# A change to a kernel

A Trainium2 kernel in raw Bass. Each change is traced through the code before it is run; then its result is given, and at the end why.

## The inputs

From the reference program:

~~~python
D_MODEL = 1024
BATCH = 1
SEQ = 128
DEPTH = 2
DEC_BATCH = 1
DEC_SEQ = 256
PAST_LEN = 128
GRID_W = 64
EPS = 1e-6
CONV_CH = 512
CONV_WIDTH = 31
N_Q_HEADS = 8
N_KV_HEADS = 2
Q_PER_KV = N_Q_HEADS // N_KV_HEADS
HEAD_DIM = 128
Q_BLOCK = 128
ROPE_THETA = 10000.0
ATTN_WIDTH = N_Q_HEADS * HEAD_DIM
KV_WIDTH = N_KV_HEADS * HEAD_DIM
IN0_WIDTH = 2 * CONV_CH + ATTN_WIDTH + 2 * KV_WIDTH
OUT0_WIDTH = CONV_CH + ATTN_WIDTH
SPLIT0 = [CONV_CH, 2 * CONV_CH, 2 * CONV_CH + ATTN_WIDTH, 2 * CONV_CH + ATTN_WIDTH + KV_WIDTH]
RET_HEADS = 8
RET_DK = 128
RET_DV = 256
RET_CHUNK = 128
RET_QK_WIDTH = RET_HEADS * RET_DK
RET_V_WIDTH = RET_HEADS * RET_DV
IN1_WIDTH = 2 * RET_QK_WIDTH + 3 * RET_V_WIDTH
SPLIT1 = [RET_QK_WIDTH, 2 * RET_QK_WIDTH, 2 * RET_QK_WIDTH + RET_V_WIDTH, 2 * RET_QK_WIDTH + 2 * RET_V_WIDTH]
N_GROUPS = 4
EXPERTS_PER_GROUP = 4
N_EXPERTS = N_GROUPS * EXPERTS_PER_GROUP
EXPERT_FF = 512
TOP_K = 2
~~~

The reference program's inputs, by name, type and shape:

~~~text
x_prompt: float32 [1, 128, 1024]
x_sample: float32 [1, 256, 1024]
cache_k0: float32 [1, 2, 128, 128]
cache_v0: float32 [1, 2, 128, 128]
state_ret_fwd1: float32 [1, 8, 128, 256]
state_ret_bwd1: float32 [1, 8, 128, 256]
c: float32 [1, 1024]
c_ctx: float32 [1024]
norm_mix_g0: float32 [1024]
mod_w0: float32 [1024, 6144]
mod_b0: float32 [6144]
in_w0: float32 [1024, 2560]
conv_w0: float32 [31, 512]
conv_b0: float32 [512]
conv_norm_g0: float32 [512]
conv_norm_b0: float32 [512]
q_norm_g0: float32 [128]
k_norm_g0: float32 [128]
out_w0: float32 [1536, 1024]
norm_ffn_g0: float32 [1024]
moe_grp_w0: float32 [1024, 4]
moe_grp_b0: float32 [4]
moe_rtr_w0: float32 [4, 1024, 4]
moe_rtr_b0: float32 [4, 4]
moe_w_gate0: float32 [16, 1024, 512]
moe_w_up0: float32 [16, 1024, 512]
moe_w_down0: float32 [16, 512, 1024]
norm_mix_g1: float32 [1024]
mod_w1: float32 [1024, 6144]
mod_b1: float32 [6144]
in_w1: float32 [1024, 8192]
ret_decay_fwd1: float32 [8]
ret_decay_bwd1: float32 [8]
out_w1: float32 [2048, 1024]
norm_ffn_g1: float32 [1024]
moe_grp_w1: float32 [1024, 4]
moe_grp_b1: float32 [4]
moe_rtr_w1: float32 [4, 1024, 4]
moe_rtr_b1: float32 [4, 4]
moe_w_gate1: float32 [16, 1024, 512]
moe_w_up1: float32 [16, 1024, 512]
moe_w_down1: float32 [16, 512, 1024]
final_norm_g: float32 [1024]
~~~

## The kernel

This version passes the check below. Parts that the changes do not touch are left out, as marked.

~~~python
from contextlib import ExitStack
import numpy as np
import concourse.bass as bass
from concourse import mybir
F32 = mybir.dt.float32
I32 = mybir.dt.int32
U32 = mybir.dt.uint32
ALU = mybir.AluOpType
ACT = mybir.ActivationFunctionType
AX = mybir.AxisListType.X
P = 128
D = 1024
KD = D // P
TT = 3
NT = TT * P
# ... lines 16 to 21 left out
TAPS = 31
PAD = TAPS // 2
MODW, MODS = 2048, 4
# ... lines 25 to 29 left out
QH, KH, HD = 8, 2, 128
HQK = QH + KH
QPK = QH // KH
RH, DK, DV = 8, 128, 256
NG, EG, NE = 4, 4, 16
PAIRS = NE // 2
FF = 512
CAP = 64
UNITS = NT // CAP
MORE = 10
DIRECT = PAIRS - 2
# ... lines 41 to 53 left out
def plan_retention():
# ... lines 55 to 67 left out
    e += [("A", 4, 0)] + outs(1, 0, 3) + [("B", 4, 0)] + outs(1, 3, 6) + [("A", 5, 0)] + v[0:1] + [("C", 4, 0)]
    e += v[1:2] + [("B", 5, 0)] + v[2:3] + [("A", 6, 0)] + f[0:1] + [("C", 5, 0)] + f[1:3] + [("B", 6, 0)]
    e += outs(2, 0, 3) + f[3:5] + [("A", 7, 0)] + f[5:6] + outs(2, 3, 6) + [("C", 6, 0)]
    e += [("B", 7, 0)] + [("half", 3, i) for i in range(3)] + [("C", 7, 0)] + outs(3, 0, 6)
# ... lines 72 to 79 stand in the diff
def plan_stream():
    def put(kind, layer, chunks, slots):
        for i, c in enumerate(chunks):
            STREAM.append((kind, layer, c))
            PLACE.append(slots[i % len(slots)])
    first = [("mod", 0, c) for c in range(4)] + [("in", 0, 0), ("in", 0, 1)]
    for c in range(2, 5):
        first += [("in", 0, c)] + [("mod", 0, 3 * c - 2 + i) for i in range(TT) if 3 * c - 2 + i < 12]
    first += [("mod", 1, c) for c in range(12)] + [("out", 0, c) for c in (1, 2, 0)]
    for n, (kind, layer, c) in enumerate(first):
        put(kind, layer, [c], [n % 5])
    put("moe", 0, range(6 * PAIRS), moe_slots(MOE_SLOTS[0]))
    seen = []
    for kind, step, _ in RET:
        key = ("in", 1, step) if kind == "job" else ("out", 1, step) if kind == "out" else None
# ... lines 95 to 101 stand in the diff
USES = [sum(PLACE[j] == PLACE[i] for j in range(i)) for i in range(len(STREAM))]
BEFORE = [max([j for j in range(i) if PLACE[j] == PLACE[i]], default=None) for i in range(len(STREAM))]
JOBS = {}
for _c, _k in ((0, CB), (1, CB), (2, TT), (3, TT), (4, TT)):
    for _t in range(_k):
        JOBS[(0, _c, _t)] = len(JOBS) + 1
for _kind, _s, _t in RET:
    if _kind == "job":
        JOBS[(1, _s, _t)] = len(JOBS) + 1
# ... lines 111 to 119 left out
    if s == 0:
        return FIRST_BANKS[half][t]
    return SECOND_BANKS[t][half] if s == 2 else 4 + 2 * (t % 2) + half
# ... lines 123 to 135 stand in the diff
        def sb(name, shape, dt=F32):
            return ctx.enter_context(nc.sbuf_tensor(name, shape, dt))[:]
        def sem(name):
            return ctx.enter_context(nc.semaphore(name))
        PS = ctx.enter_context(nc.psum_tensor("PS", [P, 8, 512], F32))
        ring = sb("ring", [P, NRING * SLOT])
        x = sb("x", [P, TT, D])
        hT = sb("hT", [P, KD, NT])
        gate_row = sb("gate_row", [P, 2, D])
        C = sb("C", [P, C_ALL])
# ... lines 146 to 161 left out
        def slot(i):
            if i < NRING:
                return ring[:, i * SLOT:(i + 1) * SLOT]
            o = LOW + (i - NRING) * SLOT
            return area[:, o:o + SLOT]
# ... lines 167 to 195 left out
        more = y_ov[:, 256:256 + PAIRS * (UNITS - 1)].rearrange("p (a b) -> p a b", b=UNITS - 1)
# ... lines 197 to 204 left out
        modrow, qk = a0(2, 512), a0(TT, HQK, HD)
# ... lines 206 to 209 left out
        oT = slot(5)[:, 0:QH * NT].rearrange("p (a b) -> p a b", a=QH)
# ... lines 211 to 215 left out
        z = qk.rearrange("p a b c -> p (a b c)")[:, 0:TT * CONV].rearrange("p (a b) -> p a b", a=TT)
        aT = apad.rearrange("p a b -> p (a b)")[:, 0:CB * NT].rearrange("p (a b) -> p a b", a=CB)
        s45 = cutter((ring[:, 4 * SLOT:6 * SLOT], 2 * SLOT))
# ... lines 219 to 224 stand in the diff
        a1 = cutter((area, LOW))
        yr, dec = a1(TT, 2, DV), a1(5, 2 * RH)
        a1(1776 - TT * 2 * DV - 10 * RH)
        sg1.append(a1(2, TT, 512))
        mixT, mix, stout, rtmp = a1(4, NT), a1(TT, DV), a1(2, DV), a1(2, 512)
        qtok = yr.rearrange("p a b c -> p a (b c)")
        smask_v = smask.rearrange("p a b c -> p (a b c)").rearrange("p (a b) -> p a b", a=TT)
        diag_1 = sg1[1].rearrange("p a b c -> p (a b c)")[:, 0:2 * D].rearrange("p (c k j) -> p c k j", c=2, k=KD)
        diags = [diag_0, diag_f, diag_1, diag_f]
        par_loaded, x_loaded, cache_loaded = sem("par_loaded"), [sem(f"x_loaded{t}") for t in range(TT)], sem("cache_loaded")
        ring_loaded = [sem(f"ring_loaded{i}") for i in range(NSLOT)]
        cond_ready, mod_mm, mod_copied, mod_col_mm, mod_ready, gain_ready = map(sem, (
            "cond_ready", "mod_mm", "mod_copied", "mod_col_mm", "mod_ready", "gain_ready"))
        sumsq, rms, xn_ready, xnT_mm, hT_dve, hT_act, x_ready = map(sem, (
            "sumsq", "rms", "xn_ready", "xnT_mm", "hT_dve", "hT_act", "x_ready"))
        diag_ready, gate_mm, gate_copied, proj_mm, out_slot, out_mm, out_add = map(sem, (
            "diag_ready", "gate_mm", "gate_copied", "proj_mm", "out_slot", "out_mm", "out_add"))
        sig_done, glu_done, qk_copied, qk_sq, qk_rms, qk_ready, qkT_mm, qkT_copied = map(sem, (
            "sig_done", "glu_done", "qk_copied", "qk_sq", "qk_rms", "qk_ready", "qkT_mm", "qkT_copied"))
        s_mm, s_max, exp_done, pr_ready, prT_mm, prT_copied, o_mm, o_copied, kv_out = map(sem, (
            "s_mm", "s_max", "exp_done", "pr_ready", "prT_mm", "prT_copied", "o_mm", "o_copied", "kv_out"))
        pad_zero, conv_pool, conv_dve, ln_mm, ln_var, ln_std, z_ready, zT_mm, aT_ready = map(sem, (
            "pad_zero", "conv_pool", "conv_dve", "ln_mm", "ln_var", "ln_std", "z_ready", "zT_mm", "aT_ready"))
        router_part, router_copied = sem("router_part"), sem("router_copied")
        router_mm, route_d, route_e, mem_ready, rank_mm, counts_ready, hback_mm, h_copied = map(sem, (
            "router_mm", "route_d", "route_e", "mem_ready", "rank_mm", "counts_ready", "hback_mm", "h_copied"))
        sel_ready, idx_mm, idx_ready, h_stored, gath_mm, gath_copied, egate_mm, eup_mm, silu_done, hid_ready = map(sem, (
            "sel_ready", "idx_mm", "idx_ready", "h_stored", "gath_mm", "gath_copied", "egate_mm", "eup_mm", "silu_done",
            "hid_ready"))
# ... lines 254 to 259 stand in the diff
        y1_back, y2_back = ([sem(f"y{i}_back{t}") for t in range(TT)] for i in (1, 2))
        expert_free = [sem("gate_free"), sem("up_free"), sem("down_free")]
        ov_pe, ov_act, ov_dve, ov_key, ov_stored = map(sem, ("ov_pe", "ov_act", "ov_dve", "ov_key", "ov_stored"))
        ov_picks = sem("ov_picks")
        dec_ready, mask_exp, mask_ready, job_copied, rope_done, turn_mm, turn_copied = map(sem, (
            "dec_ready", "mask_exp", "mask_ready", "job_copied", "rope_done", "turn_mm", "turn_copied"))
        kd_ready, rA_mm, smask_ready, st1_ready, rB_mm, yr_ready, yr_sq, yr_rms, mix_ready = map(sem, (
            "kd_ready", "rA_mm", "smask_ready", "st1_ready", "rB_mm", "yr_ready", "yr_sq", "yr_rms", "mix_ready"))
        mixT_mm, mixT_copied, stout_ready, state_out = map(sem, ("mixT_mm", "mixT_copied", "stout_ready", "state_out"))
# ... lines 269 to 274 stand in the diff
        def cols(t):
            return slice(t * P, (t + 1) * P)
        def cnd(t):
            return 0 if t == 0 else 1
        def arrived(eng, i):
            eng.wait_ge(ring_loaded[PLACE[i]], 16 * (USES[i] + 1))
        def wslot(i):
            kind, _, c = STREAM[i]
            wide = kind == "out" or (kind == "moe" and c % 6 >= 4)
            return slot(PLACE[i]).rearrange("p (k n) -> p k n", n=MODW if kind == "mod" else D if wide else 512)
        def released(eng, i):
# ... lines 286 to 288 left out
            elif kind == "in":
                eng.wait_ge(proj_mm, JOBS[(l, c, CB - 1 if l == 0 and c < 2 else TT - 1)])
# ... lines 291 to 293 left out
            elif kind == "out":
                eng.wait_ge(out_mm, 6 + OUT_NO[("out", c, 5)])
# ... lines 296 to 299 left out
        def _(sp):
            def fill(i, src):
                sp.dma_start(slot(PLACE[i]), src).then_inc(ring_loaded[PLACE[i]], 16)
            def free(i):
                if BEFORE[i] is not None:
                    released(sp, BEFORE[i])
            def expert(l, c):
                return (w_gate, w_up, w_down)[c % 6 // 2][l][c // 6 * 2 + c % 2]
            def kept(l, k):
                if l == 0 and k == 5:
                    sp.wait_ge(out_slot, 2)
                elif l == 0 and k > 5:
# ... lines 312 to 317 stand in the diff
                elif l == 1 and k == 6:
                    sp.wait_ge(rA_mm, 3 * RH)
                    sp.wait_ge(smask_ready, RH)
                    sp.wait_ge(kd_ready, RH)
                elif l == 1 and k > 4:
                    sp.wait_ge(rB_mm, TT * RH)
                    sp.wait_ge(yr_sq, RH)
            sp.dma_start(V[:, :], par).then_inc(par_loaded, 16)
            sp.dma_start(C[:, :], cst).then_inc(par_loaded, 16)
            for i, (kind, l, c) in enumerate(STREAM):
                if i == 2:
                    for t in range(TT):
                        sp.dma_start(x[:, t, :], x_in[t * P:(t + 1) * P, :]).then_inc(x_loaded[t], 16)
                if kind != "moe":
                    free(i)
                    if kind == "mod":
                        src = mod_w[l][c]
                    elif kind == "in":
# ... lines 336 to 341 stand in the diff
                        kept(l, PLACE[i])
                    free(i)
                    fill(i, expert(l, c))
            sp.wait_ge(expert_free[2], 2 * PAIRS - 1)
            sp.dma_start(fg, fgain).then_inc(fg_loaded, 16)
            for t in range(TT):
                sp.wait_ge(y_ready, t + 1)
                sp.dma_start(y_out[t * P:(t + 1) * P, :], h[:, t, :]).then_inc(y_stored, 16)
            sp.wait_ge(y_stored, 16 * TT)
        @block.tensor
        def _(pe):
            def modulation(l, chunks):
# ... lines 354 to 360 left out
                for c in chunks:
                    g, part = 3 * l + c // MODS, c % MODS
# ... lines 363 to 376 left out
            def norm_turn(s):
# ... lines 378 to 381 left out
                if s:
                    pe.wait_ge(hT_dve, TT * s + 4)
                    pe.wait_ge(hT_act, TT * s + 4)
            def turn_tile(s, t):
                pe.wait_ge(xn_ready, TT * s + t + 1)
                for half in range(2):
                    if t == 2 and s:
                        pe.wait_ge(hT_act if half and s != 2 else hT_dve, TT * s + 2)
# ... lines 390 to 400 left out
            def project(lhs, rhs, out, order=range(KD), first=False):
                for n, k in enumerate(order):
                    if first:
                        pe.wait_ge(hT_dve if k < 4 else hT_act, k % 4 + 1)
# ... lines 405 to 410 left out
            for c in range(2):
                i = INDEX[("in", 0, c)]
                arrived(pe, i)
                for b in range(CB):
                    project(lambda k: wslot(i)[:, k, b * P:(b + 1) * P], lambda k: hT[:, k, :], PS[:, GLU_BANK[c][b], 0:NT],
                            (0, 4, 1, 5, 2, 6, 3, 7), c == 0 and b == 0).then_inc(proj_mm, 1)
            for n in range(3 * TT):
# ... lines 418 to 423 left out
                project(lambda k: hT[:, k, cols(n % TT)], lambda k: wslot(i)[:, k, :], PS[:, n % 3, :]).then_inc(proj_mm, 1)
# ... lines 425 to 493 left out
            def out0(n):
                i = INDEX[("out", 0, (1, 2, 0)[n])]
                arrived(pe, i)
                for t in range(TT):
                    if n == 2:
                        pe.wait_ge(aT_ready, t + 1)
                    for half in range(2):
                        for k in range(4):
                            lhs = aT[:, k, cols(t)] if n == 2 else oT[:, 4 * n + k, cols(t)]
# ... lines 503 to 517 left out
            def experts(l):
# ... lines 519 to 621 left out
                def pair(p):
                    g, direct = base + p, p >= DIRECT
                    a, b, c, _, e = unit_counts(l, p)
# ... lines 625 to 696 left out
            def out1(j, part, ks):
                i, t, half = INDEX[("out", 1, j)], part // 2, part % 2
                for k in ks:
# ... lines 700 to 716 stand in the diff
                        if b == 1:
                            turn_tile(2, 2)
                        elif b == 0:
                            pe.wait_ge(x_ready, 2 * TT)
                        pe.wait_ge(hT_dve, 2 * TT + 2 + b)
                        pe.wait_ge(hT_act, 2 * TT + 2 + b)
                    project(lambda k: hT[:, k, cols(b)], lambda k: wslot(i)[:, k, :], PS[:, n % 3, :]).then_inc(proj_mm, 1)
                elif kind == "out":
                    arrived(pe, INDEX[("out", 1, a)])
# ... lines 726 to 737 stand in the diff
                elif kind == "gate":
                    gate_rows(2, [3, 4, 5, 6])
# ... lines 740 to 746 stand in the diff
                            need(pe, turn_copied, 6 * a + 2 * t + j - 1 if t else 0)
                            for i in range(4):
                                mm = pe.transpose(PS[:, 3 + j, i * P:(i + 1) * P], src[:, t, i * P:(i + 1) * P], ident)
                            mm.then_inc(turn_mm, 1)
                elif kind == "A":
                    v = v1[a // 2 % 2]
                    o = (a % 2) * DV
                    pe.wait_ge(turn_copied, 6 * (a // 4 + 1))
                    need(pe, yr_ready, TT * a)
                    for t in range(TT):
                        mm = pe.matmul(PS[:, 3, cols(t)], k1T[:, a % 4, cols(t)], q1T[:, a % 4, cols(t)],
# ... lines 758 to 764 stand in the diff
                        if i % 2:
                            mm.then_inc(rA_mm, 1)
                elif kind == "B":
                    v = v1[a // 2 % 2]
                    o = (a % 2) * DV
                    pe.wait_ge(smask_ready, a + 1)
                    need(pe, mixT_copied, 2 * a)
                    pe.wait_ge(st1_ready, a + 1)
                    pe.wait_ge(stout_ready, a + 1)
                    for t in range(TT):
# ... lines 775 to 783 left out
                        mm.then_inc(rB_mm, 1)
                elif kind == "C":
                    pe.wait_ge(mix_ready, a + 1)
# ... lines 787 to 794 left out
        def _(act):
            def mod_copies(l, chunks):
                for c in chunks:
                    if c % MODS == MODS - 1:
# ... lines 799 to 801 left out
                        act.activation(modrow[:, g % 2, :], PS[:, MOD_BANK[l] + g % 3 % 2, :], ACT.Copy).then_inc(mod_copied, 1)
            def preload(func):
                act.activation(stat[:, 62:63], eps, func)
            def norm_stats(s, t):
# ... lines 806 to 813 left out
                act.activation(stat[:, 4 + t:5 + t], stat[:, t:t + 1], ACT.Sqrt, bias=eps, scale=1.0 / D).then_inc(rms, 1)
            def norm_evac(s, t):
# ... lines 816 to 822 left out
                a.then_inc(hT_act, 1)
# ... lines 824 to 831 left out
            def first_evac():
# ... lines 833 to 835 left out
                for i in range(4):
                    k, c = 4 + i, slice(i * P, (i + 1) * P)
                    act.activation(hT[:, k, 0:P], PS[:, b[0], c], ACT.Identity, bias=modc[:, 0, k, 0:1],
                                   scale=gain[:, 0, k, 0:1])
                    act.activation(hT[:, k, P:NT].rearrange("p (a b) -> p a b", a=2), PS[:, b[1]:b[2] + 1, c],
                                   ACT.Identity, bias=modc[:, 0, k, 1:2], scale=gain[:, 0, k, 1:2]).then_inc(hT_act, 1)
            def gate_copies(s, banks):
                for i in range(4):
                    act.wait_ge(gate_mm, 4 * s + i + 1)
                    act.activation(gate_row[:, i // 2, (i % 2) * 512:(i % 2) * 512 + 512],
                                   PS[:, banks[i % len(banks)], :], ACT.Copy).then_inc(gate_copied, 1)
# ... lines 847 to 849 left out
            act.activation(cond[:, :, 0:2], V[:, V_COND:V_COND + 16].rearrange("p (k c) -> p k c", c=2),
                           ACT.Silu).then_inc(cond_ready, 1)
# ... lines 852 to 863 left out
            def head_rms(n):
                heads = 4 if n < 2 * TT else KH
                act.wait_ge(qk_sq, n + 1)
                act.activation(stat[:, 16 + 4 * (n % 2):16 + 4 * (n % 2) + heads],
                               stat[:, 24 + 4 * (n % 2):24 + 4 * (n % 2) + heads], ACT.Sqrt, bias=eps,
                               scale=1.0 / HD).then_inc(qk_rms, 1)
# ... lines 870 to 906 left out
            for u in range(TT * QH + 3):
                if u < TT * QH:
# ... lines 909 to 911 left out
                    act.activation(pr[:, u % 3, 0:n], PS[:, 3 + u % 2, 0:n], ACT.Exp, bias=stat[:, 46 + u % 2:47 + u % 2],
                                   scale=HD ** -0.5, accum_out=stat[:, 48 + u % 2:49 + u % 2]).then_inc(exp_done, 1)
# ... lines 914 to 935 left out
            def experts(l):
# ... lines 937 to 960 left out
                def unit(p, a, b, at, stored, n, bound):
# ... lines 962 to 968 left out
                    act.activation(sgate, PS[:, 0, :], ACT.Silu).then_inc(ov_act, 1)
# ... lines 970 to 972 left out
                    act.activation(hidT.rearrange("p a b -> p (a b)"), PS[:, 4, :], ACT.Copy).then_inc(ov_act, 1)
# ... lines 974 to 981 left out
                def scale_back(t):
                    act.wait_ge(y1_back[t], 16 * (l + 1))
                    act.activation(y1[l][t], y1[l][t], ACT.Identity, scale=there[:, 0, t:t + 1]).then_inc(y1_scaled, 1)
                def pair(p):
                    g, direct = base + p, p >= DIRECT
                    a, b, c, o, _ = unit_counts(l, p)
# ... lines 988 to 994 left out
                    act.activation(sgate, PS[:, 0, :], ACT.Silu).then_inc(silu_done, 1)
# ... lines 996 to 1001 left out
                    if direct:
                        act.wait_ge(selT_mm, d + 1)
                        act.activation(selT.rearrange("p a b -> p (a b)"), PS[:, 7, 0:NT], ACT.Copy).then_inc(selT_copied, 1)
                    act.wait_ge(hidT_mm, g + 1)
                    act.activation(hidT.rearrange("p a b -> p (a b)"), PS[:, 4, :], ACT.Copy).then_inc(hidT_copied, 1)
# ... lines 1007 to 1011 left out
                    else:
                        need(act, pair_stored, 16 * (DIRECT * l + p))
                        for half in range(2):
                            act.wait_ge(down_mm, 2 * g + half + 1)
                            act.activation(ysb[:, half * 512:half * 512 + 512], PS[:, 5 + half, :],
                                           ACT.Copy).then_inc(y_copied, 1)
# ... lines 1018 to 1045 left out
                for p in range(PAIRS):
                    pair(p)
            experts(0)
            norm(2)
# ... lines 1050 to 1055 stand in the diff
            act.wait_ge(dec_ready, 2)
            lgam = dec[:, 4, :]
            for d in range(2):
                for h0, pc in ((0, (0, 1)[d]), (1, (2, 3)[d])):
                    act.activation(dec[:, h0, d * RH:(d + 1) * RH], lgam[:, d * RH:(d + 1) * RH], ACT.Exp,
                                   scale=C[:, C_POS + pc:C_POS + pc + 1])
            act.activation(dec[:, 2, :], lgam, ACT.Exp, scale=float(P)).then_inc(dec_ready, 1)
            for a in range(RH):
                for d in range(2):
                    o = (C_DF, C_DB)[d]
                    i = act.activation(masks[:, a, d, :], C[:, o:o + P], ACT.Exp, scale=lgam[:, d * RH + a:d * RH + a + 1])
# ... lines 1067 to 1073 stand in the diff
                        act.wait_ge(gate_mm, 12)
                    if a[0] == "q":
                        need(act, mix_ready, 4 * part)
                        if part == 0:
                            act.wait_ge(gate_copied, 8)
                    dst = {"q": qtok, "k": ktok, "v": v1[part % 2]}.get(a[0])
                    if a[0] in "fb":
                        dst = sg1[part % 2][:, "fb".index(a[0]), :, :]
                        need(act, mix_ready, 2 * (part - 1))
                    if a[0] == "v":
# ... lines 1084 to 1091 stand in the diff
                    for t in range(TT):
# ... lines 1093 to 1099 stand in the diff
                    act.activation(stout.rearrange("p a b -> p (a b)"), PS[:, 4, :], ACT.Copy).then_inc(stout_ready, 1)
                    act.wait_ge(stout_ready, a + 1)
                    for d in range(2):
                        act.dma_start(st_out[d][a], stout[:, d, :]).then_inc(state_out, 16)
                elif kind == "B":
# ... lines 1105 to 1114 left out
                    act.activation(stat[:, 24:30], stat[:, 16:22], ACT.Sqrt, bias=eps, scale=1.0 / DV).then_inc(yr_rms, 1)
                elif kind == "C":
# ... lines 1117 to 1125 left out
                    act.activation(mixT[:, o:o + 2, cols(2)], PS[:, 7, 0:2 * P].rearrange("p (a b) -> p a b", a=2),
                                   ACT.Copy).then_inc(mixT_copied, 1)
# ... lines 1128 to 1136 left out
        def _(pool):
# ... lines 1138 to 1177 left out
                i = pool.tensor_tensor(masks[:, a, :, :], masks[:, a, :, :],
                                       C[:, C_MF:C_MF + 2 * P].rearrange("p (a b) -> p a b", a=2), ALU.mult)
                i.then_inc(mask_ready, 1)
# ... lines 1181 to 1193 stand in the diff
        def _(dve):
            links = [0]
            def mark(ins):
# ... lines 1197 to 1201 left out
            def mod_columns(l, n, a, b, sites):
# ... lines 1203 to 1210 left out
                for s in sites:
                    scale = KD * (1 + 3 * (s % 2))
# ... lines 1213 to 1227 left out
            def norm(s, ahead=0):
                l, shift = s // 2, 24 * (s % 2)
                def evac(t):
# ... lines 1231 to 1235 left out
                    i.then_inc(hT_dve, 1)
# ... lines 1237 to 1242 left out
            def first_norm():
# ... lines 1244 to 1248 left out
                for k in range(4):
                    c = slice(k * P, (k + 1) * P)
                    dve.tensor_scalar(hT[:, k, 0:P], PS[:, b[0], c], gain[:, 0, k, 0:1], modc[:, 0, k, 0:1], ALU.mult, ALU.add)
                    dve.tensor_scalar(hT[:, k, P:NT].rearrange("p (a b) -> p a b", a=2), PS[:, b[1]:b[2] + 1, c],
                                      gain[:, 0, k, 1:2], modc[:, 0, k, 1:2], ALU.mult, ALU.add).then_inc(hT_dve, 1)
# ... lines 1254 to 1259 left out
            def rope(a, b, src, heads, t):
                cos = C[:, C_COS + P * (t - 1):C_COS + P * t].unsqueeze(1).to_broadcast([P, heads, P])
                sin = C[:, C_SIN + P * (t - 1):C_SIN + P * t].rearrange("p (x y j) -> p x y j", x=2, y=2)
                dve.tensor_tensor(a, src, cos, ALU.mult)
                for x in range(2):
                    s4 = src[:, :, 64 * x:64 * x + 64].rearrange("p h (y j) -> p h y j", y=2)
                    b4 = b[:, :, 64 * x:64 * x + 64].rearrange("p h (y j) -> p h y j", y=2)
                    for y in range(2):
                        i = dve.tensor_tensor(b4[:, :, y, :], s4[:, :, 1 - y, :],
                                              sin[:, x, y, :].unsqueeze(1).to_broadcast([P, heads, 32]), ALU.mult)
                link(i)
                return dve.tensor_tensor(src, a, b, ALU.add)
# ... lines 1272 to 1274 left out
            for b in range(CB):
                dve.wait_ge(sig_done, b + 1)
                dve.wait_ge(proj_mm, JOBS[(0, 0, b)])
# ... lines 1278 to 1281 left out
            last = [None] * 3
# ... lines 1283 to 1324 left out
            first, block2 = taps[early:], [(2, j) for j in range(TAPS)]
# ... lines 1326 to 1353 left out
            for i in range(6):
# ... lines 1355 to 1357 left out
                part = tm[:, (i % 5) * 512:(i % 5) * 512 + 512]
# ... lines 1359 to 1364 left out
            def experts(l):
# ... lines 1366 to 1473 left out
                def pair(p):
                    g, direct, last = base + p, p >= DIRECT, p == PAIRS - 1
                    a, b, c, _, e = unit_counts(l, p)
# ... lines 1477 to 1551 left out
                    with dve.Else():
# ... lines 1553 to 1561 left out
                        need(dve, ov_picks, e)
                        dve.sem_inc(ov_picks, UNITS)
                        need(dve, ov_key, e)
                        dve.sem_inc(ov_key, UNITS)
                    if direct and not last:
                        dve.wait_ge(x_added, 6 * d + 6)
                    dve.nop()
                for p in range(PAIRS):
# ... lines 1570 to 1589 stand in the diff
                    dve.wait_ge(out_mm, 6 + OUT_NO[ev])
                    if OUT_NO[ev] == 1:
                        dve.wait_ge(gate_copied, 12)
                    need(dve, rope_done, ROPED[ev])
                    dve.tensor_tensor(rtmp[:, 0, :], PS[:, UNTIL[ev] % 3, :], gate_row[:, cnd(t), s],
                                      ALU.mult).then_inc(out_add, 1)
                    dve.wait_ge(out_add, OUT_NO[ev])
                    i = dve.tensor_tensor(x[:, t, s], x[:, t, s], rtmp[:, 0, :], ALU.add)
# ... lines 1598 to 1619 left out
                elif kind == "B":
                    need(dve, mix_ready, a)
                    for t in range(TT):
                        own, state = ((6, None), (7, 3), (4, 5))[t]
                        dve.wait_ge(rB_mm, TT * a + t + 1)
# ... lines 1625 to 1634 left out
                elif kind == "C":
# ... lines 1636 to 1638 left out
                    dve.wait_ge(job_copied, COPY_NO[("job", f"b{a // 2}", 2)])
# ... lines 1640 to 1645 left out
                    dve.tensor_tensor(mix, yr[:, :, 0, :], yr[:, :, 1, :], ALU.add).then_inc(mix_ready, 1)
# ... lines 1647 to 1710 left out
        return nc.dram_tensor(name, v.shape, _mybir.dt.from_np(v.dtype), kind="ExternalInput").ap()
# ... lines 1712 to 1732 left out
~~~

## The check

Each version is built for the chip and then run in the instruction-level simulator with its race detector on. The run must end, and the outputs must be finite and agree with the reference within bounds. A version can fail by a data race, a semaphore race, a deadlock, NaN or inf, wrong values, a read of memory that it has not written, or a refusal by the build. The simulator fills memory that was never written with NaN and refuses most reads of bytes that still belong to an earlier tile.

## Change 1, to the kernel above

~~~diff
--- before.py
+++ after.py
@@ -72,8 +72,10 @@
     return e
 RET = plan_retention()
 STREAM, PLACE = [], []
-MOE_SLOTS = ((2, 3, 6, 7, 4, 0, 5, 1), (4, 3, 6, 1, 0, 5, 7, 2))
+MOE_SLOTS = ((2, 3, 6, 7, 4, 0, 5, 1), (4, 6, 2, 3, 0, 5, 7, 1))
 LANDING = 6 * DIRECT - 2
+TERMS, SUMS = 1, 2
+HALF = 256
 def moe_slots(order):
     n = len(order)
     return [order[(c if c < LANDING + n else c + 1) % n] for c in range(6 * PAIRS)]
@@ -95,7 +97,7 @@
         if key and key not in seen:
             seen.append(key)
     for n, (kind, layer, c) in enumerate(seen):
-        put(kind, layer, [c], [(3, 0, 1, 2)[n % 4]])
+        put(kind, layer, [c], [TERMS if n == len(seen) - 1 else (3, 0)[n % 2]])
     put("moe", 1, range(6 * PAIRS), moe_slots(MOE_SLOTS[1]))
 plan_stream()
 INDEX = {key: i for i, key in enumerate(STREAM)}
@@ -123,13 +125,25 @@
 def unit_counts(l, p):
     n, d = (UNITS - 1) * (PAIRS * l + p), (UNITS - 1) * (2 * l + max(p - DIRECT, 0))
     return [n * STEPS[0][i] + d * (STEPS[1][i] - STEPS[0][i]) for i in range(3)] + [n - d, UNITS * (PAIRS * l + p)]
-SHARED = [e for e in RET if e[0] in ("job", "out")]
-ROPES = [e for e in SHARED if e[0] == "job" and e[1][0] in "qk" and e[2] > 0]
+PLAIN = ("q0",)
+STEPS1 = [st for kind, st, t in RET if kind == "job" and t == 0 and st not in PLAIN]
+PAIR_NO = {st: n for n, st in enumerate(STEPS1)}
+def bank_uses(ev):
+    kind, st, t = ev
+    if kind == "job" and st in PAIR_NO and t:
+        return [("prod", st, 0), ("prod", st, 1)] if t == 1 else [("prod", st, 2)]
+    return [ev] if kind in ("job", "out") else []
+JOB_EVENTS = [e for e in RET if e[0] == "job"]
+OUT_EVENTS = [e for e in RET if e[0] == "out"]
+SHARED = [use for e in RET for use in bank_uses(e)]
+ROPES = [e for e in JOB_EVENTS if e[1][0] in "qk" and e[2] > 0]
 UNTIL = {e: n for n, e in enumerate(SHARED)}
-COPY_NO = {e: n + 1 for n, e in enumerate([e for e in SHARED if e[0] == "job"])}
-OUT_NO = {e: n + 1 for n, e in enumerate([e for e in SHARED if e[0] == "out"])}
+COPIED = [e for e in JOB_EVENTS if e[2] == 0 or e[1] in PLAIN or (e[1][0] in "fb" and e[2] == 2)]
+COPY_NO = {e: n + 1 for n, e in enumerate(COPIED)}
+OUT_NO = {e: n + 1 for n, e in enumerate(OUT_EVENTS)}
 ROPE_NO = {e: n + 1 for n, e in enumerate(ROPES)}
-ROPED = {e: sum(r in RET[:RET.index(e)] for r in ROPES) for e in SHARED}
+ROPED = {e: sum(r in RET[:RET.index(e)] for r in ROPES) for e in OUT_EVENTS}
+LAST_JOB = JOBS[(1,) + JOB_EVENTS[-1][1:]]
 def backbone_kernel(nc, x_in, cst, par, fgain, cache_k, cache_v, st_in, mod_w, in_w, out_w, w_gate,
                     w_up, w_down, y_out, new_k, new_v, st_out):
     with ExitStack() as ctx:
@@ -219,6 +233,9 @@
         sg1, v1 = [s45(2, TT, 512)], [s45(TT, 512)]
         k1T, q1T = s45(4, NT), s45(4, NT)
         s6, s7 = cutter((slot(6), SLOT)), cutter((slot(7), SLOT))
+        term = slot(TERMS).rearrange("p (a k n) -> p a k n", a=4, k=4)
+        hsum = slot(SUMS)[:, 0:4 * 512].rearrange("p (a k n) -> p a k n", a=4, k=4)
+        products = slot(SUMS)[:, 4 * 512:5 * 512]
         masks, ktok, kd = s6(RH, 2, P), s6(TT, 512), s6(4, P)
         v1.append(s7(TT, 512))
         st0, st1, smask = s7(2, 2, DV), s7(2, DV), s7(2, TT, P)
@@ -254,6 +271,8 @@
         hidT_mm, hidT_copied, down_mm, y_copied, pair_stored, rows_ready, y1_scaled = map(sem, (
             "hidT_mm", "hidT_copied", "down_mm", "y_copied", "pair_stored", "rows_ready", "y1_scaled"))
         early_ready = sem("early_ready")
+        hsum_ready, term_ready, prod_mm, sums_done = map(sem, ("hsum_ready", "term_ready", "prod_mm", "sums_done"))
+        prod_copied = sem("prod_copied")
         yd_filled, combined, selw_ready, selT_mm, selT_copied, y_gated, scat_mm, x_added = map(sem, (
             "yd_filled", "combined", "selw_ready", "selT_mm", "selT_copied", "y_gated", "scat_mm", "x_added"))
         g_loaded = [sem("g_loaded0"), sem("g_loaded1")]
@@ -269,6 +288,11 @@
         st_loaded = [sem("st_loaded0"), sem("st_loaded1")]
         y_ready, y_stored, fg_loaded = sem("y_ready"), sem("y_stored"), sem("fg_loaded")
         dve_chain, pool_chain = sem("dve_chain"), sem("pool_chain")
+        def target(step):
+            part = int(step[1])
+            dst = sg1[part % 2][:, "fb".index(step[0]), :, :] if step[0] in "fb" else {
+                "q": qtok, "k": ktok, "v": v1[part % 2]}[step[0]]
+            return dst.rearrange("p a b -> p (a b)")
         def need(eng, s, value):
             if not isinstance(value, int) or value > 0:
                 eng.wait_ge(s, value)
@@ -312,6 +336,9 @@
                     sp.wait_ge(o_mm, 2 * TT)
                     sp.wait_ge(kv_out, 64)
                     sp.wait_ge(conv_pool, 1)
+                elif l == 1 and k == SUMS:
+                    sp.wait_ge(proj_mm, LAST_JOB)
+                    sp.wait_ge(sums_done, 6 * len(STEPS1) - 4)
                 elif l == 1 and k == 4:
                     sp.wait_ge(mix_ready, 6)
                     sp.wait_ge(rB_mm, TT * 6)
@@ -336,6 +363,8 @@
                         src = in_w[l][c if l == 0 else STEP_CHUNK[c[0]] + int(c[1])]
                     else:
                         src = out_w[l][c]
+                    if PLACE[i] == TERMS and l == 1 and kind == "out":
+                        sp.wait_ge(proj_mm, LAST_JOB)
                     fill(i, src)
                 else:
                     if c < NSLOT:
@@ -700,17 +729,48 @@
                     mm = pe.matmul(PS[:, UNTIL[("out", j, part)] % 3, :], mixT[:, k, cols(t)],
                                    wslot(i)[:, k, half * 512:half * 512 + 512], start=k == 0, stop=k == 3)
                 return mm
+            def bank_free(n):
+                if n >= 3:
+                    kind, st, t = SHARED[n - 3]
+                    if kind == "job":
+                        pe.wait_ge(job_copied, COPY_NO[SHARED[n - 3]])
+                    elif kind == "out":
+                        pe.wait_ge(out_add, OUT_NO[SHARED[n - 3]])
+                    elif t == 0:
+                        pe.wait_ge(prod_copied, 2 * PAIR_NO[st] + 2)
+                    else:
+                        pe.wait_ge(sums_done, 6 * PAIR_NO[st] + 3 * t)
+            def product(n, j, lhs, rhs):
+                for k in range(4):
+                    mm = pe.matmul(PS[:, n % 3, j * HALF:(j + 1) * HALF], lhs(k), rhs(k), start=k == 0, stop=k == 3)
+                return mm
             for ev in RET:
                 kind, a, b = ev
-                if kind in ("job", "out"):
+                if ev in UNTIL:
                     n = UNTIL[ev]
-                    if n >= 3:
-                        before = SHARED[n - 3]
-                        if before[0] == "job":
-                            pe.wait_ge(job_copied, COPY_NO[before])
-                        else:
-                            pe.wait_ge(out_add, OUT_NO[before])
-                if kind == "job":
+                    bank_free(n)
+                if kind == "job" and ev not in UNTIL:
+                    w, m = wslot(INDEX[("in", 1, a)]), PAIR_NO[a]
+                    first, second, third = (UNTIL[("prod", a, i)] for i in range(3))
+                    if b == 1:
+                        bank_free(first)
+                        product(first, 0, lambda k: hT[:, k, cols(1)], lambda k: w[:, k, 0:HALF])
+                        product(first, 1, lambda k: hT[:, 4 + k, cols(1)], lambda k: w[:, 4 + k, 0:HALF]).then_inc(prod_mm, 1)
+                        bank_free(second)
+                        if m == 0:
+                            pe.wait_ge(hsum_ready, 4)
+                        product(second, 0, lambda k: hsum[:, 3, k, :], lambda k: w[:, 4 + k, HALF:2 * HALF])
+                        pe.wait_ge(term_ready, 4 * m + 3)
+                        pe.wait_ge(prod_copied, 2 * m + 1)
+                        product(first, 0, lambda k: hsum[:, 2, k, :], lambda k: term[:, 2, k, :]).then_inc(proj_mm, 1)
+                    else:
+                        pe.wait_ge(term_ready, 4 * m + 4)
+                        product(second, 1, lambda k: hT[:, 4 + k, cols(2)], lambda k: term[:, 3, k, :]).then_inc(prod_mm, 1)
+                        bank_free(third)
+                        for j in range(2):
+                            mm = product(third, j, lambda k: hsum[:, j, k, :], lambda k: term[:, j, k, :])
+                        mm.then_inc(proj_mm, 1)
+                elif kind == "job":
                     i = INDEX[("in", 1, a)]
                     arrived(pe, i)
                     if a == "q0":
@@ -726,12 +786,7 @@
                     pe.wait_ge(mixT_copied, 2 * (2 * a + 2))
                     out1(a, b, range(2 if ("half", a, b) in RET else 0, 4)).then_inc(out_mm, 1)
                 elif kind == "half":
-                    n = UNTIL[("out", a, b)]
-                    before = SHARED[n - 3]
-                    if before[0] == "job":
-                        pe.wait_ge(job_copied, COPY_NO[before])
-                    else:
-                        pe.wait_ge(out_add, OUT_NO[before])
+                    bank_free(UNTIL[("out", a, b)])
                     arrived(pe, INDEX[("out", 1, a)])
                     pe.wait_ge(mixT_copied, 2 * (2 * a + 1))
                     out1(a, b, range(2))
@@ -740,7 +795,7 @@
                 elif kind == "turn":
                     if a == 0:
                         pe.wait_ge(gate_copied, 12)
-                    pe.wait_ge(job_copied, COPY_NO[("job", f"k{a}", 2)])
+                    pe.wait_ge(job_copied, COPY_NO[("job", f"k{a}", 0)])
                     pe.wait_ge(rope_done, ROPE_NO[("job", f"k{a}", 2)])
                     for t in range(TT):
                         for j, src in enumerate((qtok, ktok)):
@@ -758,7 +813,8 @@
                                        start=True, stop=True)
                     mm.then_inc(rA_mm, 1)
                     pe.wait_ge(kd_ready, a + 1)
-                    pe.wait_ge(job_copied, COPY_NO[("job", f"v{a // 2}", 2)])
+                    pe.wait_ge(job_copied, COPY_NO[("job", f"v{a // 2}", 0)])
+                    pe.wait_ge(sums_done, 6 * PAIR_NO[f"v{a // 2}"] + 6)
                     for i, t in enumerate((0, 0, 1, 2)):
                         mm = pe.matmul(PS[:, 4 + i // 2, (i % 2) * DV:(i % 2 + 1) * DV], kd[:, i, :], v[:, t, o:o + DV],
                                        start=True, stop=True)
@@ -1050,6 +1106,22 @@
             def load_state(a):
                 for d in range(2):
                     act.dma_start(st0[:, a % 2, d, :], st_in[d][a]).then_inc(st_loaded[a % 2], 16)
+            def copy_products(a):
+                n, part = PAIR_NO[a], int(a[1])
+                if a[0] == "q":
+                    need(act, mix_ready, 4 * part)
+                elif a[0] == "k":
+                    need(act, kd_ready, 4 * part)
+                elif a[0] == "v":
+                    need(act, rB_mm, TT * 2 * (part - 1))
+                else:
+                    need(act, mix_ready, 2 * (part - 1))
+                act.wait_ge(prod_mm, 2 * n + 1)
+                need(act, sums_done, 6 * n - 4)
+                act.activation(products, PS[:, UNTIL[("prod", a, 0)] % 3, :], ACT.Copy).then_inc(prod_copied, 1)
+                act.wait_ge(proj_mm, JOBS[(1, a, 1)])
+                act.activation(target(a)[:, 1024 + HALF:1536], PS[:, UNTIL[("prod", a, 0)] % 3, 0:HALF],
+                               ACT.Copy).then_inc(prod_copied, 1)
             load_state(0)
             load_state(1)
             act.activation(dec[:, 4, :], V[:, V_DEC:V_DEC + 16], ACT.Exp).then_inc(dec_ready, 1)
@@ -1067,7 +1139,13 @@
                 i.then_inc(mask_exp, 1)
             for ev in RET:
                 kind, a, b = ev
-                if kind == "job":
+                if kind == "job" and a in PAIR_NO and b == 1:
+                    copy_products(a)
+                elif kind == "job" and ev in COPY_NO and ev not in UNTIL:
+                    g = sg1[int(a[1]) % 2][:, "fb".index(a[0]), 1:TT, :]
+                    act.wait_ge(sums_done, 6 * PAIR_NO[a] + 6)
+                    act.activation(g, g, ACT.Silu).then_inc(job_copied, 1)
+                elif kind == "job" and ev in COPY_NO:
                     act.wait_ge(proj_mm, JOBS[(1, a, b)])
                     bank, part = UNTIL[ev] % 3, int(a[1])
                     if a == "f1" and b == 0:
@@ -1084,8 +1162,8 @@
                         need(act, rB_mm, TT * 2 * (part - 1))
                     if a[0] == "k":
                         need(act, kd_ready, 4 * part)
-                    act.activation(dst[:, b, :], PS[:, bank, :], ACT.Silu if a[0] in "fb" else ACT.Copy,
-                                   scale=DK ** -0.5 if a[0] == "k" else 1.0).then_inc(job_copied, 1)
+                    act.activation(dst[:, b, :], PS[:, bank, :],
+                                   ACT.Silu if a[0] in "fb" else ACT.Copy).then_inc(job_copied, 1)
                 elif kind == "gate":
                     gate_copies(2, [3, 4, 5, 6])
                 elif kind == "turn":
@@ -1093,7 +1171,7 @@
                         for j, dst in enumerate((q1T, k1T)):
                             act.wait_ge(turn_mm, 6 * a + 2 * t + j + 1)
                             act.activation(dst[:, :, cols(t)], PS[:, 3 + j, :].rearrange("p (a b) -> p a b", a=4),
-                                           ACT.Copy).then_inc(turn_copied, 1)
+                                           ACT.Copy, scale=DK ** -0.5 if j else 1.0).then_inc(turn_copied, 1)
                 elif kind == "A":
                     act.wait_ge(rA_mm, 3 * a + 2)
                     need(act, state_out, 32 * a)
@@ -1181,13 +1259,13 @@
             pool.wait_ge(dec_ready, 3)
             for a in range(RH):
                 step = f"k{a // 4}"
-                pool.wait_ge(job_copied, COPY_NO[("job", step, 2)])
+                pool.wait_ge(job_copied, COPY_NO[("job", step, 0)])
                 pool.wait_ge(rope_done, ROPE_NO[("job", step, 2)])
                 need(pool, rA_mm, 3 * a)
                 for i, (t, d) in enumerate(((0, 0), (0, 1), (1, 0), (2, 1))):
                     o = (a % 4) * P
                     w = pool.tensor_scalar(kd[:, i, :], ktok[:, t, o:o + P], dec[:, 1, d * RH + a:d * RH + a + 1],
-                                           None, ALU.mult)
+                                           DK ** -0.5, ALU.mult, ALU.mult)
                 w.then_inc(kd_ready, 1)
             experts(1)
         @block.vector
@@ -1570,20 +1648,74 @@
                     pair(p)
             experts(0)
             norm(2)
+            dve.wait_ge(hT_dve, 2 * TT + 4)
+            dve.wait_ge(hT_act, 2 * TT + 4)
+            a11, a12 = hT[:, 0:4, cols(1)], hT[:, 4:8, cols(1)]
+            a21, a22 = hT[:, 0:4, cols(2)], hT[:, 4:8, cols(2)]
+            dve.tensor_tensor(hsum[:, 0], a21, a22, ALU.add).then_inc(hsum_ready, 1)
+            dve.tensor_tensor(hsum[:, 1], a11, a21, ALU.subtract).then_inc(hsum_ready, 1)
+            dve.wait_ge(hsum_ready, 1)
+            dve.tensor_tensor(hsum[:, 2], hsum[:, 0], a11, ALU.subtract).then_inc(hsum_ready, 1)
+            dve.wait_ge(hsum_ready, 3)
+            dve.tensor_tensor(hsum[:, 3], a12, hsum[:, 2], ALU.subtract).then_inc(hsum_ready, 1)
             gate_diag(2)
             dve.wait_ge(dec_ready, 1)
             dve.tensor_scalar(dec[:, 4, :], dec[:, 4, :], -1.0, None, ALU.mult).then_inc(dec_ready, 1)
             dve.wait_ge(dec_ready, 3)
+            def roped(ev):
+                _, a, b = ev
+                src = (qtok if a[0] == "q" else ktok)[:, b, :].rearrange("p (a b) -> p a b", a=4)
+                need(dve, rope_done, ROPE_NO[ev] - 1)
+                rope(rtmp[:, 0, :].rearrange("p (a b) -> p a b", a=4), rtmp[:, 1, :].rearrange("p (a b) -> p a b", a=4),
+                     src, 4, b).then_inc(rope_done, 1)
+            def pair_sums(a, b):
+                m = PAIR_NO[a]
+                if b == 0:
+                    i = INDEX[("in", 1, a)]
+                    w = wslot(i)
+                    arrived(dve, i)
+                    if m:
+                        dve.wait_ge(proj_mm, JOBS[(1, STEPS1[m - 1], 2)])
+                    low, high = w[:, 0:4, :], w[:, 4:8, :]
+                    for j, (u, v) in enumerate(((low[:, :, HALF:], low[:, :, 0:HALF]), (high[:, :, HALF:], low[:, :, HALF:]),
+                                                (high[:, :, HALF:], term[:, 0]), (high[:, :, 0:HALF], term[:, 2]))):
+                        if j > 1:
+                            dve.wait_ge(term_ready, 4 * m + (1, 3)[j - 2])
+                        dve.tensor_tensor(term[:, j], u, v, ALU.subtract).then_inc(term_ready, 1)
+                    return
+                dst = target(a)
+                middle, last = dst[:, 512 + HALF:1024 + HALF], dst[:, 1024 + HALF:1536]
+                if b == 1:
+                    dve.wait_ge(prod_copied, 2 * m + 1)
+                    dve.tensor_tensor(dst[:, 512:512 + HALF], products[:, 0:HALF], products[:, HALF:],
+                                      ALU.add).then_inc(sums_done, 1)
+                    return
+                second, third = (PS[:, UNTIL[("prod", a, i)] % 3, :] for i in (1, 2))
+                dve.wait_ge(prod_copied, 2 * m + 2)
+                dve.tensor_tensor(last, last, products[:, 0:HALF], ALU.add).then_inc(sums_done, 1)
+                dve.wait_ge(prod_mm, 2 * m + 2)
+                dve.wait_ge(sums_done, 6 * m + 2)
+                dve.tensor_tensor(middle.rearrange("p (a b) -> p a b", a=2), last.unsqueeze(1).to_broadcast([P, 2, HALF]),
+                                  second.rearrange("p (a b) -> p a b", a=2), ALU.add).then_inc(sums_done, 1)
+                dve.wait_ge(proj_mm, JOBS[(1, a, 2)])
+                dve.wait_ge(sums_done, 6 * m + 3)
+                dve.tensor_tensor(last, last, third[:, 0:HALF], ALU.add).then_inc(sums_done, 1)
+                dve.tensor_tensor(middle, middle, third, ALU.add).then_inc(sums_done, 1)
+                dve.wait_ge(sums_done, 6 * m + 4)
+                dve.tensor_tensor(last, last, third[:, HALF:], ALU.add).then_inc(sums_done, 1)
             order = [e for e in RET if e != ("C", 6, 0)]
             order.insert(order.index(("out", 2, 3)), ("C", 6, 0))
             for ev in order:
                 kind, a, b = ev
-                if kind == "job" and a[0] in "qk" and b:
-                    src = (qtok if a[0] == "q" else ktok)[:, b, :].rearrange("p (a b) -> p a b", a=4)
+                if kind == "job" and a in PAIR_NO:
+                    pair_sums(a, b)
+                    if a[0] in "qk" and b == 2:
+                        dve.wait_ge(sums_done, 6 * PAIR_NO[a] + 6)
+                        roped(("job", a, 1))
+                        roped(ev)
+                elif kind == "job" and b and a[0] in "qk":
                     dve.wait_ge(job_copied, COPY_NO[ev])
-                    need(dve, rope_done, ROPE_NO[ev] - 1)
-                    rope(rtmp[:, 0, :].rearrange("p (a b) -> p a b", a=4), rtmp[:, 1, :].rearrange("p (a b) -> p a b", a=4),
-                         src, 4, b).then_inc(rope_done, 1)
+                    roped(ev)
                 elif kind == "out":
                     t, half = b // 2, b % 2
                     s = slice(half * 512, half * 512 + 512)
~~~

### Trace

1. Hunks in order.
- `MOE_SLOTS[1]` reordered; `TERMS, SUMS = 1, 2` and `HALF = 256` added.
- Layer-1 "in"/"out" chunks move to slots 3 and 0 alternately, the last to slot 1.
- `bank_uses`, `SHARED`, `COPY_NO`, `ROPED`, `LAST_JOB`: recount of the PSUM banks 0-2 and of copies. Every step but q0 replaces tiles 1 and 2 by three bank uses.
- Views `term` (slot 1), `hsum` and `products` (slot 2); five semaphores; `target`.
- SP: `kept` for slot 2, and a wait before filling slot 1.
- PE: `bank_free`, `product`, the seven-product branch, waits in turn and A.
- ACT: `copy_products`, the in-place Silu, and the k scale moved to the turn copy. Pool: the same scale in `kd`.
- DVE: `hsum`, `pair_sums`, `roped`.

2. Algebra. Take A rows as tiles 1 and 2, and B as low/high k by left/right columns. `hsum` 0..3 are S1=a21+a22, S3=a11-a21, S2=S1-a11, S4=a12-S2. `term` 0..3 are T1=B12-B11, T3=B22-B12, T2=B22-T1, and B21-T2 (= -T4). The products are A11B11=P1, A12B21=P2, S4B22=P3, S2T2=P6, A22(-T4)=-P4, S1T1=P5, S3T3=P7. DVE forms P1+P2 at 512:768 (C11). `last` becomes P6+P1=U2. `middle` (768:1280) becomes U2+[P3,-P4], then +[P5,P7]. `last` becomes U2+P5+P7. So C12=U2+P3+P5, C21=U2-P4+P7 and C22=U2+P5+P7, all as the seven-product scheme demands. The values are right.

3. Shapes. `term` is 4·4·256=4096 words and an "in" slot is 8·512=4096. `hsum` is 4·4·128=2048 words, followed by `products` of 512, so slot 2 holds both. `middle` is 512 wide and matches `second` and `third`. Each DVE instruction here has at most one PSUM input, which the Trainium skill's PSUM page requires (a second would read as zeros).

4. Accumulation flags. P1 and P2 share one bank, each with `start=k == 0`. Does P2's start damage P1? P1's group is already complete; the PSUM page says that start clears bits over the bank and not data, so P1 stays readable. P6 restarts columns 0:256 only after `prod_copied` 2m+1. In the second bank P3 is complete before -P4 starts. Nothing is lost.

5. `hsum` inputs. DVE waits `hT_dve` and `hT_act` at 2·3+4=10. `first_norm` raises `hT_dve` by 4 and each later site by 3, so after site 2 it is 4+3+3=10. PE turns the third tile inside q0's tile 1, whose bank uses 0..2 take no `bank_free` wait, so DVE's wait cannot block it. S2 waits for one increment (S1), S4 for three; both are closed.

6. Slots 1 and 2 before their first write. Both held layer-0 expert weights. PE read those before the site-2 transposes that DVE has just waited behind, and layer 1 loads no stream chunk into slot 2 until moe 1. Slot 1 gets only the last out chunk, behind `proj_mm` at `LAST_JOB`, which follows every read of `term`. Slot 2's first moe-1 fill waits that and `sums_done` 6·len-4 = 6(m+1)-4 = 6m+2 for the last m, which is exactly the last sum reading `products`. Closed.

7. Semaphores for m=0. `term_ready` 1..4: the third write waits 1, the fourth waits 3, PE's P6 waits 3 and -P4 waits 4. `prod_mm`: 1 after P2, 2 after -P4. `prod_copied`: 1 after P1/P2, 2 after P6. `sums_done`: C11=1, U2=2, middle=3 (waits 2), last=4 (waits 3), middle=5, last=6 (waits 4). For m=1 the first term write waits for the previous step's tile-2 `proj_mm`, and the `products` overwrite waits `sums_done` 6·1-4=2. The last step behaves likewise.

8. Is a weight slot refilled while DVE still subtracts from it? Release of an "in" chunk waits tile 2's `proj_mm`; that follows PE's `term_ready` 4m+4, which counts all four reads. Closed.

9. Bank release. "prod" 0 frees at `prod_copied` 2m+2, "prod" 1 at `sums_done` 6m+3, "prod" 2 at 6m+6; each is the final reader. P6 rewrites its bank after ACT's first copy completed. Could a bank use between tile 1 and tile 2 reach second+3 and stall for ever? In the printed tail only A, B or C events sit between those tiles (`v[1:2]`, B5, `v[2:3]`; `f[3:5]`, A7, `f[5:6]`), which take no shared bank.

10. Consumers. A waits `job_copied` for v tile 0 and `sums_done` +6. f/b: ACT's Silu on tiles 1:3 waits +6 and its increment is the count that C waits for. `COPIED` lists events in ACT's program order. k: the scale leaves `ktok`, enters `k1T` through `scale=... if j` and `kd` through the second mult; rope is linear, so the scale appears once in each. Turn and Pool wait tile 0's copy plus the rope of tile 2, and that rope follows tile 1's rope and all six sums.

11. Rope timing. Both ropes now run at tile 2's event, while `ROPED` of an out counts a tile-1 rope from its RET position. An out between tile 1 and tile 2 of q1 or k1 would make DVE wait on itself. The lines placing q1 and k1 are left out; the printed part of RET shows no such place.

12. Two streaming slots. Chunk n needs chunk n-2 finished. In the tail: v3, f3, out 2, b3, out 3. out 2 follows v3, b3 follows `f[1:3]`, and out 3 has slot 1 with all jobs ahead of it. SP's `LAST_JOB` wait precedes the "half" events' need. No cycle; earlier RET lines are left out.

13. MoE order. `LANDING`=34, so chunks 42 onward skip `order[2]`, which stays free after chunk 34. That slot was 6 in both layers and is now 2 in layer 1. If the landing buffer is fixed at slot 6, layer 1 fills it again at chunk 41. The landing buffer's definition is left out, so this cannot be decided here; it remains the largest doubt.

14. Weighing. The arithmetic, counts, bank releases and slot reuse all close on printed lines. The riskiest new access is P6 over P1's bank, closed by `pe.wait_ge(prod_copied, 2 * m + 1)`. Remaining risk lies in unprinted lines: the landing slot and the rope placement. The forecast is a pass.

Verdict before the run: it passes the check (chance of passing: 66 in 100).

### Result

The version passed the check. It also gave the right result on a Trainium2 chip.

## Why change 1 passed

A near version deadlocked:

~~~text
DeadlockException: Deadlock detected!
simulate(): machine quiescent with 25 timeline(s) still parked — deadlock:
  core 0 I-10767: parked on SemWait { wait: SyncWait { sync_type: semaphore, id: 123, ant_name: Some("hT_dve"), wait_mode: sem_ge_imm, wait_value: Some(12), wait_reg: None }, receive_overhead_ns: 11 }
  core 0 I-223: parked on SemWait { wait: SyncWait { sync_type: semaphore, id: 129, ant_name: Some("proj_mm"), wait_mode: sem_ge_imm, wait_value: Some(23), wait_reg: None }, receive_overhead_ns: 0 }
[cut]
~~~

From that version to this one (the hunks that bear on the fault; 10 others are left out):

~~~diff
--- before.py
+++ after.py
@@ -1647,6 +1649,6 @@
             experts(0)
             norm(2)
-            dve.wait_ge(hT_dve, 3 * TT + 4 - 1)
-            dve.wait_ge(hT_act, 3 * TT + 4 - 1)
+            dve.wait_ge(hT_dve, 2 * TT + 4)
+            dve.wait_ge(hT_act, 2 * TT + 4)
             a11, a12 = hT[:, 0:4, cols(1)], hT[:, 4:8, cols(1)]
             a21, a22 = hT[:, 0:4, cols(2)], hT[:, 4:8, cols(2)]
~~~

The break that the near version shows is in the new gate ahead of the `hsum` sums. It must follow the last write of `hT` by site 2 (counting from 0) without asking for increments that the same engine makes later. `dve.wait_ge(hT_dve, 2 * TT + 4)` asks for 10: `first_norm` gives 4, and sites 1 and 2 give 3 each. PE's wait for q0's tile 2, `2 * TT + 2 + b`, is also 10.

The near version asked for `3 * TT + 4 - 1`, which is 12, and its message shows a wait parked on `hT_dve` at 12. Site 3's increments come later on the same DVE queue, so 12 could never be reached. The rule is from the code: a queue cannot pass a wait that only its own later work can meet. Without `hsum`, PE could not get past `pe.wait_ge(hsum_ready, 4)` as the passing version has it; the near version's PE lines are not printed. Layer 0 has 17 jobs, so the parked `proj_mm` 23 is the sixth job of layer 1, likely a release or reader behind that stall; the message does not name its engine.

The 10 other hunks between the two versions are not printed, and the shown message says nothing of them. In the passing version P6 overwrites P1 only after `pe.wait_ge(prod_copied, 2 * m + 1)`, and each bank is freed at its last reader's count.

The trace in hindsight. The forecast was right. Step 5 decided it: 2·3+4=10, matched against 4+3+3. Recounted: the 17 layer-0 jobs, the seven-product identities of step 2, `sums_done` 1 to 6, the release counts 2m+2, 6m+3 and 6m+6, and slot 6 at chunk 41. Steps 11, 12 and 13 rested partly on left-out lines (the head of RET, the landing buffer), and said so; step 5 also assumes that q0 is first in RET. The pass answers those doubts for this schedule: no rope wait blocked on itself, the two streaming slots did not lock, and the new `MOE_SLOTS` order caused no failure. Step 14 ranked P6 over P1's bank as riskiest; the near run points to the `hT` wait of step 5.

To carry over. When a change adds a wait on a running count to the one engine that raises that count, sum the increments issued ahead of the wait on that queue and check that the target does not exceed them.
